# A change to a kernel

A Trainium2 kernel in raw Bass. Each change is traced through the code before it is run; then its result is given, and at the end why.

## The inputs

From the reference program:

~~~python
D_MODEL = 1024
BATCH = 1
SEQ = 256
DEPTH = 1
DEC_BATCH = 1
DEC_SEQ = 64
PAST_LEN = 512
CHUNK = 64
D_MIX = D_MODEL
GLA_HEADS = 4
GLA_WIDTH = D_MIX // 2
GLA_DV = GLA_WIDTH // GLA_HEADS
GLA_DK = GLA_DV // 2
GLA_KW = GLA_HEADS * GLA_DK
GATE_RANK = 16
GATE_TAU = 16.0
POOL_WIDTH = D_MIX - GLA_WIDTH
POOL_GROUPS = 4
POOL_GC = POOL_WIDTH // POOL_GROUPS
POOL_WINDOWS = (2, 4, 8, 16)
POOL_BUF = max(POOL_WINDOWS) - 1
SPLITS = (GLA_KW, 2 * GLA_KW, 2 * GLA_KW + GLA_WIDTH, 2 * GLA_KW + 2 * GLA_WIDTH,
          2 * GLA_KW + 2 * GLA_WIDTH + GATE_RANK)
D_IN = 2 * GLA_KW + 2 * GLA_WIDTH + GATE_RANK + POOL_WIDTH
N_MEM = 256
MEM_HEADS = 4
MEM_HD = D_MODEL // MEM_HEADS
N_EXPERTS = 32
TOP_K = 4
D_FF = D_MODEL
SWIGLU_ALPHA = 1.702
SWIGLU_LIMIT = 7.0
MOE_BLOCK = 128
EPS = 1e-6
kernel_name = "hymba_gla_pool_memxattn_moe_stream_step"
_drawn_inputs = setup_inputs
def setup_inputs(seed: int = 0) -> dict:
    key = jax.random.key(seed)
    ks = iter(jax.random.split(key, 40))
    f32 = jnp.float32
    def nrm(shape, s):
        return jax.random.normal(next(ks), shape, f32) * s
    def gain(n):
        return 1.0 + 0.05 * jax.random.normal(next(ks), (DEPTH, n), f32)
    return {
        "x_prompt": nrm((BATCH, SEQ, D_MODEL), 1.0),
        "x_sample": nrm((DEC_BATCH, DEC_SEQ, D_MODEL), 1.0),
        "mem_prompt": nrm((BATCH, N_MEM, D_MODEL), 1.0),
        "state_gla": nrm((DEPTH, DEC_BATCH, GLA_HEADS, GLA_DK, GLA_DV), 0.5),
        "state_pool": nrm((DEPTH, DEC_BATCH, POOL_BUF, POOL_WIDTH), 1.0),
        "cache_mem_k": nrm((DEPTH, DEC_BATCH, N_MEM, MEM_HEADS, MEM_HD), 1.0),
        "cache_mem_v": nrm((DEPTH, DEC_BATCH, N_MEM, MEM_HEADS, MEM_HD), 1.0),
        "norm_mix": gain(D_MODEL),
        "w_in": nrm((DEPTH, D_MODEL, D_IN), D_MODEL ** -0.5),
        "w_gate": nrm((DEPTH, GATE_RANK, GLA_KW), GATE_RANK ** -0.5),
        "b_gate": nrm((DEPTH, GLA_KW), 0.1),
        "gla_gain": gain(GLA_WIDTH),
        "pool_w": nrm((DEPTH, POOL_GROUPS, POOL_GC, POOL_GC), POOL_GC ** -0.5),
        "pool_scale": gain(POOL_WIDTH),
        "w_out": nrm((DEPTH, D_MIX, D_MODEL), D_MIX ** -0.5),
        "norm_mem_q": gain(D_MODEL),
        "norm_mem_kv": gain(D_MODEL),
        "w_mq": nrm((DEPTH, D_MODEL, D_MODEL), D_MODEL ** -0.5),
        "w_mk": nrm((DEPTH, D_MODEL, D_MODEL), D_MODEL ** -0.5),
        "w_mv": nrm((DEPTH, D_MODEL, D_MODEL), D_MODEL ** -0.5),
        "w_mo": nrm((DEPTH, D_MODEL, D_MODEL), D_MODEL ** -0.5),
        "norm_moe": gain(D_MODEL),
        "w_router": nrm((DEPTH, D_MODEL, N_EXPERTS), D_MODEL ** -0.5),
        "b_router": nrm((DEPTH, N_EXPERTS), 0.01),
        "w_up": nrm((DEPTH, N_EXPERTS, D_MODEL, 2 * D_FF), D_MODEL ** -0.5),
        "b_up": nrm((DEPTH, N_EXPERTS, 2 * D_FF), 0.01),
        "w_down": nrm((DEPTH, N_EXPERTS, D_FF, D_MODEL), D_FF ** -0.5),
        "b_down": nrm((DEPTH, N_EXPERTS, D_MODEL), 0.01),
        "norm_final": gain(D_MODEL)[0],
    }
def setup_inputs(seed=0):
    import zlib
    import numpy as np
    out = dict(_drawn_inputs(seed))
    spreads = {}
    factors = {'norm_mem_q': 2.783, 'b_up': 8.0, 'b_down': 8.0}
    for name, (base, spread) in spreads.items():
        noise = np.random.default_rng([zlib.crc32(name.encode()), seed]).standard_normal(out[name].shape)
        drawn = base * np.exp(spread * noise) if base else spread * noise
        out[name] = __import__('jax').numpy.asarray(drawn.astype(out[name].dtype))
    for name, factor in factors.items():
        out[name] = (out[name] * factor).astype(out[name].dtype)
    return out
~~~

## The kernel

This version passes the check below. Parts that the changes do not touch are left out, as marked.

~~~python
from contextlib import ExitStack, contextmanager
import concourse.bass as bass
from concourse import mybir
F32 = mybir.dt.float32
F32R = mybir.dt.float32r
I32 = mybir.dt.int32
ALU = mybir.AluOpType
ACT = mybir.ActivationFunctionType
AX = mybir.AxisListType
P = 128
D = 1024
KT = D // P
LP, LS = 256, 64
NT = LP + LS
TILES = [(0, 128), (128, 128), (256, 64)]
HEADS, DK, DV = 4, 64, 128
KW, GW = HEADS * DK, HEADS * DV
# ... lines 18 to 20 left out
POOL = 512
BUF = 15
UP_P, UP_S = BUF + LP, BUF + LS
UPAD = UP_P + UP_S
NMEM, AH, AHD = 256, 4, 256
E = 32
# ... lines 27 to 32 left out
COL = dict(q=0, k=KW, v=2 * KW, g=2 * KW + GW, r=2 * KW + 2 * GW, u=2 * KW + 2 * GW + RANK)
class Jobs:
    def __init__(self, table):
        self.job, self.order, count = {}, [], {"A": 0, "D": 0}
        for n, (name, last) in enumerate(table):
            count[last] += 1
            self.job[name] = (n, last, count[last])
            self.order.append((last, count[last]))
    def bank(self, name):
        return self.job[name][0] % 8
    def filled_at(self, name):
        return self.job[name][0] + 1
# ... lines 45 to 49 left out
def job_table():
# ... lines 51 to 53 left out
    t += [(f"KTp{i}", "A") for i in range(4)]
# ... lines 55 to 64 left out
    t += [("o0", "D"), ("o1", "D")]
    t += [(f"oT{i}", "D") for i in range(4)]
    t += [(f"out{i}", "D") for i in range(KT)]
    t += [(f"mq{i}", "D") for i in range(KT)] + [("rms1", "D")]
    t += [(f"s{i}", "A") for i in SCORES]
    t += [("PT4", "D"), ("PT0", "D"), ("PT1", "D"), ("PV4", "A"), ("PV0", "D"), ("PT2", "D"), ("PT3", "D"), ("PV1", "D")]
    t += [("aoT", "D"), ("PV2", "D"), ("PV3", "D")]
    t += [("mo0", "D"), ("mo1", "D")]
    for i in range(2, 7):
        t += [(f"mo{i}", "D"), (f"x2_{i - 2}", "A")]
    t += [("mo7", "D"), ("rpart", "A"), ("x2_5", "A"), ("x2_6", "A"), ("router", "D"), ("x2_7", "A")]
    t += [("rank", "D")]
    return t
def build(nc, a, o):
    J = Jobs(job_table())
    with ExitStack() as ctx:
        sems = {}
        def S(name):
            if name not in sems:
                sems[name] = ctx.enter_context(nc.semaphore(name))
            return sems[name]
# ... lines 86 to 97 left out
        def reg(at, n):
            return place(at, n, 0)
        def parts(at, n, k=KT):
            return place(at, n, 1).rearrange("p (k f) -> p k f", k=k)
        RA, RB0, RB1, RD, RP = 0, 16384, 24576, 32768, 40960
        upA = reg(RA, 16384).rearrange("p (k f) -> p k f", k=KT)
        upB = reg(RB0, 16384).rearrange("p (k f) -> p k f", k=KT)
        wdn = reg(RD, 8192).rearrange("p (k f) -> p k f", k=KT)
        wlast = reg(RA + 8192, 8192).rearrange("p (k f) -> p k f", k=KT)
        c = RP
        def take(n):
            nonlocal c
            r = reg(c, n); c += n
            return r
        ident, iota = take(128), take(128)
        OH_at = c
        tri, ones, below = take(128), take(128), take(128)
        bupT = take(E * 16).rearrange("p (e f) -> p e f", e=E)
        GT_at = c
        wr = take(KT * E).rearrange("p (k e) -> p k e", k=KT)
        gwr = take(KT * E).rearrange("p (k e) -> p k e", k=KT)
        vec = take(40)
        small = take(152)
        brout = take(E)
        g_mix, g_memq, g_memkv, g_moe = (vec[:, 8 * i:8 * i + 8] for i in range(4))
        g_gla, pscale = vec[:, 32:36], vec[:, 36:40]
        XT_at = c; xT = take(2560).rearrange("p (k t) -> p k t", k=KT)
        GX_at = c; take(2560)
        CAT_at = c; catT = take(2560).rearrange("p (k t) -> p k t", k=KT)
        SP_at = c
        upad = take(4 * UPAD).rearrange("p (g t) -> p g t", g=4)
        rstdb = take(NT)
        rT = take(NT)
        wgate = take(KW)
        wr_col = take(KT * 32).rearrange("p (k c) -> p k c", k=KT)
# ... lines 133 to 147 left out
        ms1, rs1, rs1p, rs1n = (small[:, 132 + 3 * i:135 + 3 * i] for i in range(4))
        xtok = reg(RB1, 3072).rearrange("p (i d) -> p i d", i=3)
        mem = reg(GX_at, 2048).rearrange("p (i d) -> p i d", i=2)
        memT = reg(RB1 + 5120, 2048).rearrange("p (k m) -> p k m", k=KT)
        memH, memL = parts(RB1 + 3072, 2048), parts(RB1 + 5120, 2048)
        mem0 = rstdb[:, 0:256]
        wmkH, wmkL = parts(RA, 8192), parts(RB0, 8192)
        wmvH, wmvL = parts(RA + 8192, 8192), parts(RD, 8192)
        qkH, qkL = parts(RD, 4096), parts(RA, 4096)
        vH, vL = parts(RD + 4096, 4096), parts(RA + 4096, 4096)
        gH, gL = parts(RD + 4096, 4096), parts(RA + 8192, 4096)
        uH, uL = parts(RD, 4096), parts(RA + 12288, 4096)
# ... lines 160 to 172 stand in the diff
        kT = reg(RB0 + 7552, 640).rearrange("p (r t) -> p r t", r=2)
        w_qk = reg(RA, 4096).rearrange("p (k f) -> p k f", k=KT)
        w_v = reg(RA + 4096, 4096).rearrange("p (k f) -> p k f", k=KT)
        w_g = reg(RA + 8192, 4096).rearrange("p (k f) -> p k f", k=KT)
        w_u = reg(RA + 12288, 4096).rearrange("p (k f) -> p k f", k=KT)
        la0 = reg(CAT_at, 768).rearrange("p (i f) -> p i f", i=3)
        la1 = reg(CAT_at + 768, 768).rearrange("p (i f) -> p i f", i=3)
        at = RA
        def takeA(n):
            nonlocal at
            r = reg(at, n); at += n
            return r
        bT = takeA(640).rearrange("p (r t) -> p r t", r=2)
        eb = takeA(640).rearrange("p (r t) -> p r t", r=2)
        enb = takeA(640).rearrange("p (r t) -> p r t", r=2)
        ebl = takeA(640).rearrange("p (r t) -> p r t", r=2)
        kdT = takeA(640).rearrange("p (r t) -> p r t", r=2)
        qdz = takeA(1280).rearrange("p (h t) -> p h t", h=4)
        klz = takeA(1280).rearrange("p (c f) -> p c f", c=5)
        AT = takeA(1536).rearrange("p (i h t) -> p i h t", i=3, h=4)
# ... lines 193 to 223 stand in the diff
        U = reg(XT_at, 1024)
        XG = U[:, 0:512]
        sg = U[:, 0:512].rearrange("p (k s) -> p k s", k=KT)
        glu = U[:, 512:1024].rearrange("p (k s) -> p k s", k=KT)
        lin = reg(XT_at + 1024, 512).rearrange("p (k s) -> p k s", k=KT)
        XTe = reg(XT_at + 1536, 512).rearrange("p (q h s) -> p q h s", q=4, h=2)
        lin_last = reg(XT_at + 1536, 512).rearrange("p (k s) -> p k s", k=KT)
        YH_at = XT_at + 2048
        YH = [place(YH_at, 512, 1), place(x_at, 512, 1)]
        Y, YL = reg(x_at + 512, 1024), place(x_at + 512, 1024, 1)
        OH = reg(OH_at, 384).rearrange("p (i s) -> p i s", i=3)
        GT = place(GT_at, NT, 1)
# ... lines 236 to 247 left out
        nfinal = reg(RB0, D)
        wide2 = reg(RB0 + D, 3 * D).rearrange("p (i d) -> p i d", i=3)
        gate_stack, bias_stack = YH[0][0:96, 0:NT], YL[0:96, :]
        filled, freed = S("bank_filled"), {"A": S("bank_read_by_act"), "D": S("bank_read_by_dve")}
        def took(eng, name):
            eng.wait_ge(filled, J.filled_at(name))
        def has(eng, name):
            last, n = J.freed_at(name)
            eng.wait_ge(freed[last], n)
# ... lines 257 to 263 left out
        def high(act, part, whole):
            return act.activation(part, whole, ACT.Copy)
        def low(dve, part, whole, upper):
            return dve.tensor_tensor(part, whole, upper.bitcast(F32), ALU.subtract)
        def product3(pe, out, lhs, rhs, start, stop):
            (lh, ll), (rh, rl) = lhs, rhs
            for n, (l_, r_) in enumerate(((lh, rl), (ll, rh), (lh, rh))):
                ins = pe.matmul(out, l_, r_, start=start and n == 0, stop=stop and n == 2)
            return ins
# ... lines 273 to 276 left out
        def bank(name, n=512, rows=P):
            return ps[0:rows, J.bank(name), 0:n]
# ... lines 279 to 306 left out
        def moe_sync(sp):
# ... lines 308 to 345 left out
            sp.wait_ge(S("v_out"), 16)
            sp.wait_ge(S("states_out"), 32)
            sp.wait_ge(S("hist_out"), 32)
# ... lines 349 to 378 left out
        def down_product(pe, w, k0, nk, rows=lin, at_bank=6):
            for k in range(k0, k0 + nk):
                for n_ in range(2):
                    ins = pe.matmul(ps[64 * n_:64 * n_ + 64, at_bank, :], rows[:, k, :],
# ... lines 383 to 512 left out
        def moe_act(act):
# ... lines 514 to 533 left out
            def one(e, h, pair, first, last):
# ... lines 535 to 552 left out
                if not first:
# ... lines 554 to 559 left out
                    behind = isinstance(e, int) and e >= E - 2
                    if not behind:
# ... lines 562 to 564 left out
                    if not behind:
# ... lines 566 to 602 left out
        def moe_dve(dve):
# ... lines 604 to 710 left out
            with overflowing(dve), dve.Fori(0, E) as e:
                for b in range(1, NBLK):
# ... lines 713 to 721 left out
                    if h == 1:
                        for i, (t0, rows) in enumerate(TILES):
                            dve.wait_ge(S("combine"), pair * 3 + 3 + i + 1)
                            dve.tensor_tensor(acc[0:rows, i, :], ps[0:rows, 4 - 2 * i:6 - 2 * i, :].rearrange("p b f -> p (b f)"),
                                              acc[0:rows, i, :], ALU.add).then_inc(S("combined"), 1)
# ... lines 727 to 743 left out
        def _(sp):
            def load(dst, src, name):
                sp.dma_start(dst, src).then_inc(S(name), 16)
            load(memT[:, 0:2, :], a["memT"][:, 0:2, :], "memT_in0")
            for k in range(4):
                load(wmk[:, k, :], a["w_mk"][:, k, :], f"wmk_in{k}")
                if k == 0:
                    load(memT[:, 2:8, :], a["memT"][:, 2:8, :], "memT_in1")
            for i in (2, 3):
                load(wmk[:, 2 * i:2 * i + 2, :], a["w_mk"][:, 2 * i:2 * i + 2, :], f"wmk_in{i + 2}")
            def load_wmv(i):
                load(wmv[:, 2 * i:2 * i + 2, :], a["w_mv"][:, 2 * i:2 * i + 2, :], f"wmv_in{i}")
            load_wmv(0)
            load_wmv(1)
            load(mem[:, :, :], a["mem_prompt"][0].rearrange("(i p) d -> p i d", p=P), "mem_in")
            load_wmv(2)
            load_wmv(3)
            load(xT[:, :, :], a["xT"], "xT_in")
            load(xtok[:, 0:2, :], a["x_prompt"][0].rearrange("(i p) d -> p i d", p=P), "x_in")
            load(xtok[0:LS, 2, :], a["x_sample"][0], "x_in")
            load(bupT, a["bupT"], "bup_in")
            sp.wait_ge(filled, J.filled_at("K3"))
            load(w_qk, a["w_qk"], "wqk_in")
            load(w_v, a["w_v"], "wv_in")
            sp.wait_ge(filled, J.filled_at("V3"))
            load(w_u, a["w_u"], "wu_in")
# ... lines 770 to 806 stand in the diff
            pool.memset(ident[:, :], 0.0).then_inc(S("const0"), 1)
            pool.memset(tri[:, :], 1.0 / 16.0).then_inc(S("const0"), 1)
            pool.memset(ones[:, :], 1.0).then_inc(S("const0"), 1)
            pool.memset(below[:, :], 1.0).then_inc(S("const0"), 1)
            pool.memset(small[:, :], 1.0).then_inc(S("const0"), 1)
            pool.wait_ge(S("const0"), 1)
            pool.affine_select(out=ident[:, :], in_=ident[:, :], compare_op=ALU.not_equal, fill=1.0, base=0,
                               pattern=[[-1, P]], channel_multiplier=1).then_inc(S("const1"), 1)
            pool.wait_ge(S("const0"), 5)
            pool.dma_start(wr_col, a["w_r"]).then_inc(S("gate_in"), 16)
            pool.dma_start(wgate[0:97, :], a["gate3"]).then_inc(S("gate_in"), 16)
            pool.affine_select(out=tri[:, :], in_=tri[:, :], compare_op=ALU.is_ge, fill=0.0, base=0,
                               pattern=[[1, P]], channel_multiplier=-1).then_inc(S("const2"), 1)
# ... lines 820 to 825 left out
            pool.memset(upad[:, :, 0:BUF], 0.0)
            pool.dma_start(wr, a["w_router"][0].rearrange("(k p) e -> p k e", p=P)).then_inc(S("router_in"), 16)
            pool.dma_start(brout, a["b_router"].broadcast_to([P, E])).then_inc(S("router_in"), 16)
            pool.dma_start(prev, a["prevT"]).then_inc(S("prev_in"), 16)
# ... lines 830 to 832 left out
            pool.dma_start(o["mem_v"][0, 0].rearrange("(i p) h d -> p i (h d)", p=P), Vp[:, :, :]).then_inc(S("v_out"), 16)
            pool.dma_start(Sbuf[4], a["state_gla"][0, 0].rearrange("(r h) d e -> (h d) r e", r=2)).then_inc(S("s0_in"), 16)
# ... lines 835 to 867 left out
            for g in range(4):
                sg_ = (s_a, s_b)[g % 2]
                for t0, n0, u0 in ((0, LP, BUF), (LP, LS, UP_P + BUF)):
# ... lines 871 to 878 left out
            pool.dma_start(o["gla_p"][0, 0].rearrange("(r h) d e -> (h d) r e", r=2), Sbuf[3]).then_inc(S("states_out"), 16)
            pool.dma_start(o["gla_s"][0, 0].rearrange("(r h) d e -> (h d) r e", r=2), Sbuf[5]).then_inc(S("states_out"), 16)
            pool.wait_ge(S("hist_copied"), 2)
            for i, name in enumerate(("pool_p", "pool_s")):
                pool.dma_start(o[name], hist[:, i]).then_inc(S("hist_out"), 16)
            has(pool, "router")
            pool.wait_ge(S("states_out"), 32)
# ... lines 886 to 896 left out
        def _(act):
            def free(ins, name):
                assert J.freed_at(name) == ("A", free.n + 1), name
# ... lines 900 to 906 left out
            def high_memory(w, wH, what, chunks):
                for i in chunks:
                    act.wait_ge(S(f"w{what}_in{i}"), 16)
                    high(act, wH[:, 2 * i:2 * i + 2, :], w[:, 2 * i:2 * i + 2, :]).then_inc(S(f"w{what}H"), 1)
            act.wait_ge(S("memT_in0"), 16)
            high_mem(1)
            for k in range(1, 4):
                act.wait_ge(S(f"wmk_in{k}"), 16)
                high(act, wmkH[:, k, :], wmk[:, k, :]).then_inc(S("wmkH"), 1)
# ... lines 916 to 918 left out
            for i in (2, 3):
                act.wait_ge(S(f"wmk_in{i + 2}"), 16)
                high(act, wmkH[:, 2 * i:2 * i + 2, :], wmk[:, 2 * i:2 * i + 2, :]).then_inc(S("wmkH"), 1)
# ... lines 922 to 935 left out
            for k in range(KT):
                act.activation(gxH[:, k, :], xT[:, k, :], ACT.Copy, scale=g_mix[:, k:k + 1]).then_inc(S("gx"), 1)
# ... lines 938 to 946 left out
            for i in range(4):
                took(act, f"K{i}")
# ... lines 949 to 952 left out
            for i in range(4):
                took(act, f"V{i}")
                free(act.activation(Vp[:, i // 2, 512 * (i % 2):512 * (i % 2) + 512], bank(f"V{i}"), ACT.Copy,
                                    scale=rsm[:, i // 2:i // 2 + 1]), f"V{i}")
            def high_in(name):
                for j, n in enumerate(split_at[name]):
                    _, w, wH, _, rows, cols = split[n - 1]
                    if name == "u":
                        took(act, ("q0", "q1", "k0", "k1")[j])
                    high(act, wH[:, rows, cols], w[:, rows, cols]).then_inc(S("w_inH"), 1)
            took(act, "V3")
            act.wait_ge(S("wqk_in"), 16)
            high_in("qk")
            for i in range(4):
                took(act, f"KTp{i}")
                free(act.activation(KTp[:, 2 * i:2 * i + 2, :].rearrange("p k m -> p (k m)"), bank(f"KTp{i}"),
                                    ACT.Copy), f"KTp{i}")
            act.wait_ge(S("wv_in"), 16)
            high_in("v")
            for j, (i0, ni, n) in enumerate(((0, 2, P), (2, 1, 64))):
                took(act, f"gate{j}")
# ... lines 974 to 984 left out
            for i, (t0, n) in enumerate(TILES):
                took(act, f"v{i}")
# ... lines 987 to 996 left out
            act.activation(upad[:, :, UP_P:UP_P + BUF], prev, ACT.Copy).then_inc(S("prev_copied"), 1)
            act.wait_ge(S("gla_zero"), 2)
            for c_ in range(5):
                i, r0 = c_ // 2, 64 * (c_ % 2)
                j = 0 if i < 2 else 1
                if c_ in (0, 4):
                    took(act, f"klT{j}")
                b = ps[r0:r0 + 64, J.bank(f"klT{j}"), 256 * (i % 2):256 * (i % 2) + 256]
                ins = act.activation(klz[r0:r0 + 64, c_, :], b, ACT.Copy)
                if c_ in (3, 4):
                    free(ins, f"klT{j}")
            has(act, "g3")
            act.activation(sgT_e, sgT_f, ACT.Sigmoid).then_inc(S("g_sigmoid"), 1)
            act.activation(small[:, 145:146], small[:, 146:147], ACT.Sqrt)
            for i in O_ORDER:
                n = TILES[i][1]
                has(act, f"o{i}")
                act.activation(osq[0:n, i, :], otok[0:n, i, :], ACT.Square).then_inc(S("o_sq"), 1)
            act.wait_ge(S("meansq"), 2)
            act.activation(small[:, 22:34], small[:, 22:34], ACT.Sqrt).then_inc(S("root"), 1)
            took(act, f"o{O_ORDER[-1]}")
# ... lines 1018 to 1025 stand in the diff
                has(act, name)
                high(act, catH[:, k, :], catT[:, k, :]).then_inc(S("catH"), 1)
            for i, t_end in enumerate((UP_P, UPAD)):
                act.activation(hist[:, i], upad[:, :, t_end - BUF:t_end], ACT.Copy).then_inc(S("hist_copied"), 1)
            for g in range(4):
                high_cat(4 + g, f"pool{g}")
            high_square(2)
            high_square(3)
            for h in range(4):
                high_cat(h, f"oT{h}")
            for k in range(KT):
                has(act, f"out{k}")
                act.activation(gxH[:, k, :], xT[:, k, :], ACT.Copy, scale=g_memq[:, k:k + 1]).then_inc(S("gx1"), 1)
# ... lines 1039 to 1045 left out
            for m, j in enumerate(SCORES):
                took(act, f"s{j}")
                act.wait_ge(S("score_max"), 2 * m + 2)
                for h2 in range(2):
                    dst = probs_s[:, h2, :] if j == SAMPLE else probs_p[:, j // 2, 2 * (j % 2) + h2, :]
# ... lines 1051 to 1056 left out
            took(act, "PV4")
            free(act.activation(ao_s, bank("PV4"), ACT.Copy), "PV4")
            def high_rows(h):
                took(act, f"PV{h}")
                act.activation(aoH[:, 2 * h:2 * h + 2, 0:LP], bank(f"PV{h}").rearrange("p (d l) -> p d l", d=2),
                               ACT.Copy).then_inc(S("aoH"), 1)
            high_rows(0)
            high_rows(1)
            took(act, "aoT")
            act.activation(sample_rows(aoH), bank("aoT").rearrange("p (g b l) -> p b g l", g=4, b=2), ACT.Copy).then_inc(S("aoH"), 1)
# ... lines 1067 to 1070 left out
            def tokens2(j):
                took(act, f"x2_{j}")
# ... lines 1073 to 1076 left out
            for k in range(KT):
                if 2 <= k < 7:
                    tokens2(k - 2)
                has(act, f"mo{k}")
                if k > 3:
                    act.wait_ge(S("sqsum2"), k - 3)
                act.activation(sq2[:, k % 3, :] if k else sq2_sum, xT[:, k, :], ACT.Square).then_inc(S("sq2"), 1)
            took(act, "rpart")
            free(act.activation(rpart, bank("rpart", NT), ACT.Copy), "rpart")
# ... lines 1086 to 1101 left out
        def _(dve):
            def free(ins, name):
                assert J.freed_at(name) == ("D", free.n + 1), (name, free.n)
# ... lines 1105 to 1114 left out
            def low_memory(w, wH, wL, what, i, n):
                dve.wait_ge(S(f"w{what}H"), n)
                low(dve, wL[:, 2 * i:2 * i + 2, :], w[:, 2 * i:2 * i + 2, :], wH[:, 2 * i:2 * i + 2, :]).then_inc(S(f"w{what}L"), 1)
            for k in range(1, 4):
                low_mem(k, k)
                dve.wait_ge(S("wmkH"), k)
                low(dve, wmkL[:, k, :], wmk[:, k, :], wmkH[:, k, :]).then_inc(S("wmkL"), 1)
# ... lines 1122 to 1142 left out
            def low_mix(k):
                dve.wait_ge(S("gx"), k + 1)
                dve.scalar_tensor_tensor(mixL[:, k, :], xT[:, k, :], g_mix[:, k:k + 1], gxH[:, k, :].bitcast(F32),
                                         ALU.mult, ALU.subtract).then_inc(S("gxL"), 1)
            def low_in(name, j):
                n = split_at[name][j]
                dve.wait_ge(S("w_inH"), n)
                _, w, wH, wL, rows, cols = split[n - 1]
                low(dve, wL[:, rows, cols], w[:, rows, cols], wH[:, rows, cols]).then_inc(S("w_inL"), 1)
            took(dve, "K3")
            for k in range(KT):
                low_mix(k)
            took(dve, "rms0")
            free(dve.tensor_copy(rstdb[:, :], bank("rms0", NT)), "rms0")
            has(dve, "rms0")
            took(dve, "r")
# ... lines 1159 to 1162 left out
            for j in range(2):
                low_in("qk", 2 + j)
                took(dve, f"q{j}")
# ... lines 1166 to 1169 left out
            for j, (i0, ni, n) in enumerate(((0, 2, P), (2, 1, 64))):
                took(dve, f"gate{j}")
                dve.tensor_scalar(la0[0:n, i0:i0 + ni, :].rearrange("p i f -> p (i f)"), bank(f"gate{j}", 256 * ni, n),
                                  0.0, None, ALU.min).then_inc(S("gate_min"), 1)
            for j in range(2):
                took(dve, f"k{j}")
# ... lines 1176 to 1182 left out
            for g in range(4):
                if g:
                    low_in("g", g - 1)
                took(dve, f"u{g}")
                b = bank(f"u{g}", NT)
                dve.tensor_tensor(upad[:, g, BUF:UP_P], b[:, 0:LP], rstdb[:, 0:LP], ALU.mult)
                free(dve.tensor_tensor(upad[:, g, UP_P + BUF:UPAD], b[:, LP:NT], rstdb[:, LP:NT], ALU.mult), f"u{g}")
            low_in("g", 3)
            for j in range(2):
                took(dve, f"cum{j}")
# ... lines 1193 to 1210 left out
            for g in range(4):
                took(dve, f"g{g}")
                free(dve.tensor_tensor(sgT[:, g, :], bank(f"g{g}", NT), rstdb[:, :], ALU.mult), f"g{g}")
            for i, (t0, n) in enumerate(TILES):
                took(dve, f"AT{i}")
# ... lines 1216 to 1219 left out
            for c_ in range(NCH):
                took(dve, f"ds{c_}")
                b = bank(f"ds{c_}", 256).rearrange("p (r f) -> p r f", r=2)
                src = {0: None, 1: Sbuf[0], 2: Sbuf[1], 3: Sbuf[2], 4: Sbuf[4]}[c_]
                dst = Sbuf[c_] if c_ < 4 else Sbuf[5]
# ... lines 1225 to 1240 left out
            def rows_out(i):
                n = TILES[i][1]
                took(dve, f"o{i}")
# ... lines 1244 to 1247 left out
            for g in range(4):
                took(dve, f"pool{g}")
                free(dve.tensor_scalar(catT[:, 4 + g, :], bank(f"pool{g}", NT), pscale[:, g:g + 1], None, ALU.mult),
                     f"pool{g}")
            rows_out(0)
            rows_out(1)
            for m, i in enumerate(O_ORDER):
                n = TILES[i][1]
                dve.wait_ge(S("o_sq"), m + 1)
                dve.tensor_reduce(sso[0:n, i, :], osq[0:n, i, :].rearrange("p (h e) -> p h e", h=4), AX.X,
                                  ALU.add).then_inc(S("o_sum"), 1)
            dve.wait_ge(S("o_sum"), 3)
# ... lines 1260 to 1266 stand in the diff
            dve.wait_ge(S("root"), 2)
            dve.reciprocal(small[:, 22:34], small[:, 22:34]).then_inc(S("rstd"), 1)
            dve.wait_ge(S("rstd"), 2)
            for i, (t0, n) in enumerate(TILES):
                v_ = otok[0:n, i, :].rearrange("p (h e) -> p h e", h=4)
                dve.tensor_tensor(v_, v_, rso[0:n, i, :].unsqueeze(2).broadcast_to([n, 4, DV]),
                                  ALU.mult).then_inc(S("o_norm"), 1)
            low_square(0, 4)
            low_square(1, 4)
            dve.wait_ge(S("silu"), 1)
            for h in range(5):
                if h < 4:
                    took(dve, f"oT{h}")
# ... lines 1280 to 1288 left out
            def low_queries(k):
                dve.wait_ge(S("gx1"), 2 * k + 1)
                dve.scalar_tensor_tensor(gxL[:, k, :], xT[:, k, :], g_memq[:, k:k + 1], gxH[:, k, :].bitcast(F32),
# ... lines 1292 to 1297 left out
            for k in range(KT):
                took(dve, f"out{k}")
# ... lines 1300 to 1309 left out
            for k in range(KT):
                took(dve, f"mq{k}")
                free(dve.tensor_copy(aqT[:, k, :], bank(f"mq{k}", NT)), f"mq{k}")
                if k in (1, 4, 7):
                    low_square(7 + k // 3)
            took(dve, "rms1")
# ... lines 1316 to 1322 left out
            def normalise(m):
# ... lines 1324 to 1328 left out
                for h2 in range(2):
                    v_ = probs_s[:, h2, :] if j == SAMPLE else probs_p[:, j // 2, 2 * (j % 2) + h2, :]
                    dve.tensor_scalar(v_, v_, rinv[:, c0 + h2:c0 + h2 + 1], None, ALU.mult).then_inc(S("probs"), 1)
            for m, j in enumerate(SCORES):
                took(dve, f"s{j}")
# ... lines 1334 to 1342 left out
            def turned(h):
                took(dve, f"PT{h}")
                dst = PTs.rearrange("p h i b l -> p (h i b l)") if h == 4 else PTp[:, h, :, :].rearrange("p i l -> p (i l)")
                free(dve.tensor_copy(dst, bank(f"PT{h}")), f"PT{h}")
            def low_rows(h, n):
                dve.wait_ge(S("aoH"), n)
                free(dve.tensor_tensor(aoL[:, 2 * h:2 * h + 2, 0:LP],
                                       bank(f"PV{h}").rearrange("p (d l) -> p d l", d=2), aoH[:, 2 * h:2 * h + 2, 0:LP].bitcast(F32),
# ... lines 1351 to 1360 left out
            dve.wait_ge(S("aoH"), 3)
            free(dve.tensor_tensor(sample_rows(aoL), bank("aoT").rearrange("p (g b l) -> p b g l", g=4, b=2),
                                   sample_rows(aoH).bitcast(F32), ALU.subtract), "aoT")
# ... lines 1364 to 1374 left out
            for k in range(KT):
                took(dve, f"mo{k}")
                free(dve.tensor_tensor(xT[:, k, :], bank(f"mo{k}", NT), xT[:, k, :], ALU.add), f"mo{k}")
                if k > 1:
                    dve.wait_ge(S("sq2"), k)
                    if k > 2:
                        dve.wait_ge(S("sqsum2"), k - 2)
                    dve.tensor_tensor(sq2_sum, sq2_sum, sq2[:, (k - 1) % 3, :], ALU.add).then_inc(S("sqsum2"), 1)
            took(dve, "router")
            router = bank("router", 3 * (E + 1)).rearrange("p (i c) -> p i c", i=3)
            dve.tensor_scalar(rs2[:, 0:2], router[:, 0:2, E], 1.0 / (32 * D), EPS, ALU.mult, ALU.add)
            dve.tensor_scalar(rs2[0:LS, 2:3], router[0:LS, 2, E:E + 1], 1.0 / (32 * D), EPS, ALU.mult,
# ... lines 1387 to 1390 left out
            for i, (t0, n) in enumerate(TILES):
                ins = dve.scalar_tensor_tensor(logit[0:n, i, :], router[0:n, i, 0:E],
                                               rs2[0:n, i:i + 1], brout[0:n, :], ALU.mult, ALU.add)
            free(ins, "router")
            has(dve, "router")
# ... lines 1396 to 1410 left out
            took(dve, "rank")
# ... lines 1412 to 1415 left out
        def _(pe):
            def begin(name):
                before = J.occupant_before(name)
                if before:
                    pe.wait_ge(freed[before[0]], before[1])
            def end(ins):
                ins.then_inc(filled, 1)
            def turn(name, pieces):
                begin(name)
                for c0, src, rows, cols in pieces:
                    ins = pe.transpose(ps[0:cols, J.bank(name), c0:c0 + rows], src, ident[0:rows, 0:rows])
                end(ins)
            def memory_product(what, wH, wL, sem):
                for j in range(4):
                    begin(f"{what}{j}")
                for k in range(KT):
# ... lines 1432 to 1441 left out
                    for j in range(4):
# ... lines 1443 to 1446 left out
                        ins = product3(pe, bank(f"{what}{j}"), (memH[:, k, m], memL[:, k, m]), (wH[:, k, f], wL[:, k, f]),
# ... lines 1448 to 1459 left out
            for k in range(KT):
                g = k % 3
                ins = pe.matmul(ps[32 * g:32 * g + 32, J.bank("r"), 0:NT], wr_col[:, k, :], xT[:, k, :], start=(k < 3),
# ... lines 1463 to 1465 left out
            for j in range(4):
                turn(f"KTp{j}", [(256 * kk + 128 * i, Kp[:, i, 128 * (2 * j + kk):128 * (2 * j + kk) + 128], P, P)
                                 for kk in range(2) for i in range(2)])
            def project3(name, part, cols, rows=P):
                wH, wL = {"qk": (qkH, qkL), "u": (uH, uL), "g": (gH, gL)}[part]
                begin(name)
                for k in range(KT):
                    ins = product3(pe, bank(name, NT, rows), (wH[:, k, cols], wL[:, k, cols]), (gxH[:, k, :], mixL[:, k, :]),
                                   k == 0, k == KT - 1)
                end(ins)
            pe.wait_ge(S("gxL"), 8)
# ... lines 1477 to 1480 left out
            for j, tiles in enumerate(((0, 1), (2,))):
                begin(f"gate{j}")
                for m, i in enumerate(tiles):
                    t0, n = TILES[i]
                    ins = pe.matmul(ps[0:n, J.bank(f"gate{j}"), 256 * m:256 * m + 256], rT[0:97, t0:t0 + n],
# ... lines 1486 to 1490 left out
            for i, (t0, n) in enumerate(TILES):
                begin(f"v{i}")
                for k in range(KT):
                    if i == 0 and k % 2 == 0:
                        pe.wait_ge(S("w_inL"), split_at["v"][k // 2])
                    ins = product3(pe, bank(f"v{i}", 512, n), (gxH[:, k, t0:t0 + n], mixL[:, k, t0:t0 + n]),
# ... lines 1497 to 1513 left out
            for j, tiles in enumerate(((0, 1), (2,))):
                begin(f"klT{j}")
                for m, i in enumerate(tiles):
                    t0, n = TILES[i]
                    for r_ in range(2):
                        ins = pe.transpose(ps[0:n, J.bank(f"klT{j}"), 256 * m + 128 * r_:256 * m + 128 * r_ + 128],
# ... lines 1520 to 1523 left out
            for i, (t0, n) in enumerate(TILES):
                begin(f"AT{i}")
                for h in range(4):
                    ins = pe.matmul(ps[0:n, J.bank(f"AT{i}"), n * h:n * h + n], kdT[:, h // 2, t0:t0 + n],
# ... lines 1528 to 1531 left out
            for c_ in range(NCH):
                i, n = c_ // 2, TILES[c_ // 2][1]
                begin(f"ds{c_}")
                for h in range(4):
                    r0, c0 = 64 * (h % 2), 128 * (h // 2)
                    ins = pe.matmul(ps[r0:r0 + 64, J.bank(f"ds{c_}"), c0:c0 + 128], klz[0:n, c_, 64 * h:64 * h + 64],
                                    vtok[0:n, i, 128 * h:128 * h + 128], start=True, stop=True)
                end(ins)
            def attended(i):
# ... lines 1541 to 1549 left out
                for h in range(4):
                    c0 = 128 * h
                    ins = pe.matmul(ps[0:n, J.bank(f"o{i}"), c0:c0 + 128], AT[0:n, i, h, 0:n], vtok[0:n, i, c0:c0 + 128],
                                    start=True, stop=False, skip_group_check=True)
                    for c_ in ((0, 1), (2, 3), (4,))[i]:
                        if c_ == 0:
                            continue
                        st = Sbuf[c_ - 1] if c_ < 4 else Sbuf[4]
                        r0 = 64 * (c_ % 2)
                        ins = pe.matmul(ps[r0:r0 + 64, J.bank(f"o{i}"), c0:c0 + 128], qdz[:, h, 64 * c_:64 * c_ + 64],
                                        st[:, h // 2, :], start=False, stop=True, skip_group_check=True)
                end(ins)
            attended(2)
            pe.wait_ge(S("pool_diff"), 8)
            pe.wait_ge(S("poolw_in"), 16)
            for g in range(4):
                begin(f"pool{g}")
                end(pe.matmul(bank(f"pool{g}", NT), poolw[:, g, :], invn[:, g, :], start=True, stop=True))
            attended(0)
            attended(1)
# ... lines 1570 to 1576 stand in the diff
            def pool_rows(k):
                if k % 2 == 0:
# ... lines 1579 to 1585 stand in the diff
                pool_rows(k)
            pe.wait_ge(S("o_norm"), 3)
            for h in range(4):
                turn(f"oT{h}", [(t0, otok[0:n, i, 128 * h:128 * h + 128], n, P) for i, (t0, n) in enumerate(TILES)])
            pool_rows(3).then_inc(S("pool_rows_used"), 1)
            has(pe, "oT3")
            for k in range(KT):
                pe.wait_ge(S("wsqL"), 1 + k // 2)
                if k == 4:
                    begin(f"out{k}")
                    pe.wait_ge(S("catL"), 8)
                elif k > 4:
                    begin(f"out{k}")
                if k >= 4:
                    square("out", k, k // 2, (catH, catL), range(4, 8), 4, None)
                for j in range(4):
                    if k == 0:
                        pe.wait_ge(S("catL"), j + 1)
                    ins = square("out", k, k // 2, (catH, catL), range(j, j + 1), None, 3)
                end(ins)
            for k in range(KT):
                pe.wait_ge(S("wsqL"), 5 + k // 2)
                begin(f"mq{k}")
                for j in range(KT):
                    if k == 0:
                        pe.wait_ge(S("gx1L"), j + 1)
                    ins = square("mq", k, 4 + k // 2, (gxH, gxL), range(j, j + 1), 0)
# ... lines 1613 to 1615 left out
            for r0, i, t0, n in ((0, 0, 0, P), (0, 1, P, P), (0, 2, LP, LS), (LS, 2, LP, LS)):
                ins = pe.matmul(ps[r0:r0 + n, J.bank("rms1"), i:i + 1], sq1[:, 0, t0:t0 + n], ones[:, 0:1],
                                start=True, stop=True)
            end(ins)
            for j in SCORES:
                begin(f"s{j}")
                has(pe, "mq7" if j not in (0, 2) else "mq3")
                if j == SAMPLE:
                    pe.wait_ge(S("ks_in"), 16)
                    for h2 in range(2):
                        for d_ in range(2):
                            for half in range(2):
                                k = 4 * half + 2 * h2 + d_
                                ins = pe.matmul(ps[64 * half:64 * half + 64, J.bank(f"s{j}"), 256 * h2:256 * h2 + 256],
                                                aqT[:, k, LP:NT], KTs[:, k, :], start=(d_ == 0), stop=(d_ == 1))
                else:
                    for h2 in range(2):
                        for d_ in range(2):
                            k = 4 * (j % 2) + 2 * h2 + d_
                            ins = pe.matmul(bank(f"s{j}")[:, 256 * h2:256 * h2 + 256], aqT[:, k, P * (j // 2):P * (j // 2) + P],
                                            KTp[:, k, :], start=(d_ == 0), stop=(d_ == 1))
                end(ins)
            def turn_probs(h):
                turn(f"PT{h}", [(256 * i + 128 * l, probs_p[:, l, h, 128 * i:128 * i + 128], P, P)
# ... lines 1640 to 1650 left out
            turn("PT4", [(256 * h + 128 * i, probs_s[:, h, 128 * i:128 * i + 128], P, P) for h in range(2) for i in range(2)])
# ... lines 1652 to 1654 left out
            has(pe, "PT4")
            pe.wait_ge(S("vs_in"), 16)
            for h2 in range(2):
                for i in range(2):
                    for half in range(2):
                        c0 = 512 * half + 256 * h2
                        ins = pe.matmul(ps[64 * half:64 * half + 64, J.bank("PV4"), 256 * h2:256 * h2 + 256],
                                        PTs[:, h2, i, half, :], Vs[:, i, c0:c0 + 256], start=(i == 0), stop=(i == 1))
# ... lines 1663 to 1669 left out
            turn("aoT", [(128 * g, ao_s[:, 128 * g:128 * g + 128], P, P) for g in range(4)])
# ... lines 1671 to 1673 left out
            def tokens2(j):
                has(pe, f"mo{j}")
                begin(f"x2_{j}")
                for i, (t0, n) in enumerate(TILES):
                    ins = pe.transpose(ps[0:n, J.bank(f"x2_{j}"), 128 * i:128 * i + 128], xT[:, j, t0:t0 + n], ident[:, :])
                end(ins)
            for k in range(KT):
                pe.wait_ge(S("wsqL"), 9 + k // 2)
                begin(f"mo{k}")
                if k < 7:
                    for h in range(4):
                        if k == 0:
                            has(pe, f"PV{h}")
                        ins = square("mo", k, 8 + k // 2, (aoH, aoL), range(2 * h, 2 * h + 2), 0)
# ... lines 1688 to 1691 left out
                square("mo", k, 8 + k // 2, (aoH, aoL), range(4), 0)
                has(pe, "mo6")
                pe.wait_ge(S("gwr"), 6)
                begin("rpart")
                part = [ps[32 * g:32 * g + 32, J.bank("rpart"), 0:NT] for g in range(4)]
                for j in range(7):
                    pe.matmul(part[j % 3], gwr[:, j, :], xT[:, j, :], start=(j < 3), stop=(j in (4, 5)))
                end(square("mo", k, 8 + k // 2, (aoH, aoL), range(4, KT), 0))
            pe.wait_ge(S("sqsum2"), 6)
            pe.matmul(part[3], ones[:, 0:32], sq2_sum, start=True, stop=False)
            has(pe, "mo7")
            pe.matmul(part[0], gwr[:, 7, :], xT[:, 7, :], start=False, stop=True)
            pe.wait_ge(S("sq2"), KT)
            end(pe.matmul(part[3], ones[:, 0:32], sq2[:, 1, :], start=False, stop=True))
            tokens2(5)
            tokens2(6)
            has(pe, "rpart")
            begin("router")
            for i, (t0, n) in enumerate(TILES):
                ins = pe.matmul(ps[0:n, J.bank("router"), (E + 1) * i:(E + 1) * (i + 1)], rpart[:, t0:t0 + n], fold,
# ... lines 1712 to 1716 left out
            for i in range(3):
                for j in range(i + 1):
                    m = TILES[j][1]
                    lhs = below16[0:m, :] if j == i else ones16[0:m, :]
                    ins = pe.matmul(ps[:, J.bank("rank"), E * i:E * i + E], lhs, sel[0:m, j, :], start=(j == 0),
# ... lines 1722 to 1724 left out
IN = ["x_prompt", "x_sample", "mem_prompt", "state_gla", "state_pool", "cache_mem_k", "cache_mem_v", "norm_mix",
      "w_in", "w_gate", "b_gate", "gla_gain", "pool_w", "pool_scale", "w_out", "norm_mem_q", "norm_mem_kv", "w_mq",
      "w_mk", "w_mv", "w_mo", "norm_moe", "w_router", "b_router", "w_up", "b_up", "w_down", "b_down", "norm_final"]
OUT = [("y_p", (1, LP, D)), ("y_s", (1, LS, D)), ("gla_p", (1, 1, HEADS, DK, DV)), ("pool_p", (P, 4, BUF)),
       ("mem_k", (1, 1, NMEM, AH, AHD)), ("mem_v", (1, 1, NMEM, AH, AHD)), ("gla_s", (1, 1, HEADS, DK, DV)),
       ("pool_s", (P, 4, BUF))]
PLAIN = ["x_prompt", "x_sample", "mem_prompt", "state_gla", "cache_mem_v", "pool_w", "w_router", "b_router",
         "b_down", "norm_final"]
def kernel(**inputs):
# ... lines 1734 to 1745 left out
    parts = {name: (COL[name], n) for name, n in (("v", GW), ("u", POOL), ("g", GW))}
    parts["qk"] = (COL["q"], 2 * KW)
# ... lines 1748 to 1750 left out
    for name, (c0, n) in parts.items():
# ... lines 1752 to 1754 left out
    for name in ("w_out", "w_mq", "w_mo"):
# ... lines 1756 to 1761 left out
    placed["prevT"] = x["state_pool"][0, 0].reshape(BUF, 4, P).transpose(2, 1, 0)
# ... lines 1763 to 1768 left out
    placed["KTs"] = rows_in(x["cache_mem_k"][0, 0].reshape(NMEM, D).T)
# ... lines 1770 to 1778 left out
    for name in ("pool_p", "pool_s"):
        got[name] = np.ascontiguousarray(got[name].transpose(2, 1, 0)).reshape(1, 1, BUF, POOL)
    return tuple(got[name] for name, _ in OUT)
~~~

## The check

Each version is built for the chip and then run in the instruction-level simulator with its race detector on. The run must end, and the outputs must be finite and agree with the reference within bounds. A version can fail by a data race, a semaphore race, a deadlock, NaN or inf, wrong values, a read of memory that it has not written, or a refusal by the build. The simulator fills memory that was never written with NaN and refuses most reads of bytes that still belong to an earlier tile.

## Change 1, to the kernel above

~~~diff
--- before.py
+++ after.py
@@ -160,13 +160,13 @@
         mixL = parts(RB0, 2560)
         Vp = reg(RB1, 2048).rearrange("p (i d) -> p i d", i=2)
         Kp = reg(CAT_at, 2048).rearrange("p (i d) -> p i d", i=2)
-        KTp = reg(RB1 + 3072, 2048).rearrange("p (k m) -> p k m", k=KT)
-        Vs = reg(RB1 + 5120, 2048).rearrange("p (i d) -> p i d", i=2)
-        Sbuf = [reg(RB1 + 2048 + 256 * i, 256) for i in range(4)] + [reg(RB1 + 7168 + 256 * i, 256) for i in range(3)]
+        KTp = reg(RB1 + 4096, 2048).rearrange("p (k m) -> p k m", k=KT)
+        Vs = reg(RB1 + 2048, 2048).rearrange("p (i d) -> p i d", i=2)
+        Sbuf = [reg(RB0 + 2560 + 256 * i, 256) for i in range(6)]
         Sbuf = [s.rearrange("p (r e) -> p r e", r=2) for s in Sbuf]
         wmk = reg(RB0, 8192).rearrange("p (k f) -> p k f", k=KT)
         wmv = reg(RD, 8192).rearrange("p (k f) -> p k f", k=KT)
-        KTs = reg(RB0 + 2048, 2048).rearrange("p (k m) -> p k m", k=KT)
+        KTs = reg(RB1 + 6144, 2048).rearrange("p (k m) -> p k m", k=KT)
         sgT = reg(RB0 + 4096, 1280).rearrange("p (g t) -> p g t", g=4)
         vtok = reg(RB0 + 5376, 1536).rearrange("p (i d) -> p i d", i=3)
         qT = reg(RB0 + 6912, 640).rearrange("p (r t) -> p r t", r=2)
@@ -193,31 +193,33 @@
         assert at <= 8192
         otok = reg(RA + 8192, 1536).rearrange("p (i d) -> p i d", i=3)
         osq = reg(RA + 9728, 1536).rearrange("p (i d) -> p i d", i=3)
-        hist = reg(RA + 11264, 8 * BUF).rearrange("p (i g t) -> p i g t", i=2, g=4)
+        hist = reg(RA + 12160, 8 * BUF).rearrange("p (i g t) -> p i g t", i=2, g=4)
         s_a = reg(RA + 12288, 4 * UPAD).rearrange("p (g t) -> p g t", g=4)
         s_b = reg(RA + 12288 + 4 * UPAD, 4 * UPAD).rearrange("p (g t) -> p g t", g=4)
         invn = reg(RA + 12288 + 8 * UPAD, 4 * NT).rearrange("p (g t) -> p g t", g=4)
         poolw = reg(GX_at, 512).rearrange("p (g f) -> p g f", g=4)
-        prev = reg(RB1 + 7168 + 512, 4 * BUF).rearrange("p (g t) -> p g t", g=4)
+        prev = take(4 * BUF).rearrange("p (g t) -> p g t", g=4)
         rT_diag = reg(CAT_at + 2048, 384).rearrange("p (i t) -> p i t", i=3)
         sgT_f = reg(RB0 + 4096, 1280)
         sgT_e = reg(RA + 9728, 1280)
         sq1 = reg(SP_at, 2560).rearrange("p (k t) -> p k t", k=KT)
-        rpart = reg(RA + 6656, NT)
+        rpart = reg(RA + 10752, NT)
         below16, ones16 = (reg(GT_at + 64 + 64 * i, 64).bitcast(mybir.dt.bfloat16) for i in range(2))
-        sq2 = reg(RA + 6976, 3 * NT).rearrange("p (k t) -> p k t", k=3)
+        sq2 = reg(RA + 11072, 3 * NT).rearrange("p (k t) -> p k t", k=3)
         aqT = reg(RB0 + 4096, 2560).rearrange("p (k t) -> p k t", k=KT)
-        probs_p = reg(RB0, 2048).rearrange("p (l h m) -> p l h m", l=2, h=4)
+        probs_p = reg(CAT_at, 2048).rearrange("p (l h m) -> p l h m", l=2, h=4)
         probs_s = reg(RB0 + 6656, 512).rearrange("p (h m) -> p h m", h=2)
-        ao_s = reg(RB0 + 7168, 512)
-        PTs = reg(RB0 + 7680, 512).rearrange("p (h i b l) -> p h i b l", h=2, i=2, b=2)
+        ao_s = reg(SP_at + 2048, 512)
+        PTs = reg(CAT_at + 2048, 512).rearrange("p (h i b l) -> p h i b l", h=2, i=2, b=2)
         PTp = reg(SP_at, 2048).rearrange("p (h i l) -> p h i l", h=4, i=2)
-        wsq = reg(RD, 8192).rearrange("p (c k f) -> p c k f", c=4, k=KT)
-        wsqH = [parts(RA + w, 2048) for w in (0, 2048, 12288, 14336)]
-        wsqL = [parts(RD + 2048 * c_, 2048) for c_ in range(4)]
+        sq_at = [RD + 2048 * c_ for c_ in range(4)] * 2 + [RA, RD, RA + 12288, RD + 4096]
+        sq_high = [RA + w for w in (0, 2048, 12288, 14336)] * 2 + [w + 2048 for w in sq_at[8:]]
+        wsq = [reg(w, 2048).rearrange("p (k f) -> p k f", k=KT) for w in sq_at]
+        wsqL, wsqH = [parts(w, 2048) for w in sq_at], [parts(w, 2048) for w in sq_high]
+        sq_behind = [None] * 4 + [f"out{2 * i + 1}" for i in range(4)] + ["mq3", "mq3", "mq7", "mq7"]
         catH, catL = parts(RA + 4096, 2560), parts(CAT_at, 2560)
         gxH, gxL = parts(GX_at, 2560), parts(RA + 8192, 2560)
-        aoH, aoL = gxH, catH
+        aoH, aoL = gxH, gxL
         Hm = reg(GX_at, 3072).rearrange("p (i d) -> p i d", i=3)
         acc = reg(GX_at + 3072, 3072).rearrange("p (i d) -> p i d", i=3)
         x_at = GX_at + 6144
@@ -770,37 +772,53 @@
             load(w_g, a["w_g"], "wg_in")
             has(sp, "V3")
             load(Vs[:, :, :], a["cache_mem_v"][0, 0].rearrange("(i p) h d -> p i (h d)", p=P), "vs_in")
+            load(KTs, a["KTs"], "ks_in")
             sp.wait_ge(filled, J.filled_at("g3"))
             load(poolw, a["pool_w"][0].rearrange("g c d -> c g d"), "poolw_in")
-            load(KTs, a["KTs"], "ks_in")
-            for i in range(4):
-                load(wsq[:, i], a["w_out"][i], f"wsq_in{i}")
+            def load_square(g):
+                w = a[("w_out", "w_mq", "w_mo")[g // 4]]
+                load(wsq[g], w[g % 4], f"wsq_in{g % 4}")
             def load_up0(i):
                 load(upA[:, 2 * i:2 * i + 2, :], up_src(0)[:, 2 * i:2 * i + 2, :], f"upA_in{i}")
-            has(sp, "oT3")
-            sp.wait_ge(S("hist_out"), 32)
-            for i in range(4):
-                has(sp, f"out{2 * i + 1}")
-                load(wsq[:, i], a["w_mq"][i], f"wsq_in{i}")
-            for i in range(4):
-                has(sp, f"mq{2 * i + 1}")
-                load(wsq[:, i], a["w_mo"][i], f"wsq_in{i}")
-            load_up0(2)
-            has(sp, "PV3")
-            sp.wait_ge(S("v_out"), 16)
-            sp.wait_ge(S("states_out"), 32)
-            for i in range(4):
+            def load_up1(i):
                 load(upB[:, 2 * i:2 * i + 2, :], up_src(1)[:, 2 * i:2 * i + 2, :], f"upB_in{i}")
             def load_down0(i):
                 load(wdn[:, 4 * i:4 * i + 4, :], down_src(0)[:, 4 * i:4 * i + 4, :], f"down_in{i}")
-            has(sp, "mo3")
+            def behind(name):
+                sp.wait_ge(filled, J.filled_at(name))
+            for g in range(4):
+                load_square(g)
+            behind("o1")
+            sp.wait_ge(S("states_out"), 32)
+            load_up1(0)
+            for g in range(4, 8):
+                has(sp, f"out{2 * (g - 4) + 1}")
+                load_square(g)
+            load_up0(1)
+            behind("mq1")
+            load_square(8)
+            load_square(9)
+            behind("mq5")
+            load_square(10)
+            load_square(11)
+            behind("s3")
+            load_up1(3)
+            behind("PT4")
+            load_up1(1)
+            behind("PV3")
+            sp.wait_ge(S("v_out"), 16)
+            load_up1(2)
+            behind("mo1")
             load_up0(0)
+            behind("mo3")
             load_down0(0)
-            has(sp, "mo7")
+            behind("mo5")
             load_up0(3)
-            sp.wait_ge(filled, J.filled_at("router"))
-            load_up0(1)
+            behind("mo7")
             load_down0(1)
+            behind("router")
+            sp.wait_ge(S("hist_out"), 32)
+            load_up0(2)
             moe_sync(sp)
         @block.gpsimd
         def _(pool):
@@ -1018,8 +1036,8 @@
             def high_square(g, rows=KT):
                 act.wait_ge(S(f"wsq_in{g % 4}"), (g // 4 + 1) * 16)
                 if g >= 4:
-                    took(act, f"{('out', 'mq', 'mo')[g // 4 - 1]}{2 * (g % 4) + 1}")
-                high(act, wsqH[g % 4][:, 0:rows], wsq[:, g % 4, 0:rows]).then_inc(S("wsqH"), 1)
+                    took(act, sq_behind[g])
+                high(act, wsqH[g][:, 0:rows], wsq[g][:, 0:rows]).then_inc(S("wsqH"), 1)
             high_square(0, 4)
             high_square(1, 4)
             def high_cat(k, name):
@@ -1260,7 +1278,7 @@
             dve.tensor_scalar(small[:, 22:34], small[:, 10:22], 1.0 / DV, EPS, ALU.mult, ALU.add).then_inc(S("meansq"), 1)
             def low_square(g, rows=KT):
                 dve.wait_ge(S("wsqH"), g + 1)
-                low(dve, wsqL[g % 4][:, 0:rows], wsq[:, g % 4, 0:rows], wsqH[g % 4][:, 0:rows]).then_inc(S("wsqL"), 1)
+                low(dve, wsqL[g][:, 0:rows], wsq[g][:, 0:rows], wsqH[g][:, 0:rows]).then_inc(S("wsqL"), 1)
             def low_cat(k, n):
                 dve.wait_ge(S("catH"), n)
                 low(dve, catL[:, k, :], catT[:, k, :], catH[:, k, :]).then_inc(S("catL"), 1)
@@ -1570,7 +1588,7 @@
             def square(name, k, g, x, js, start=None, stop=KT - 1):
                 for j in js:
                     cols = slice(128 * (k % 2), 128 * (k % 2) + 128)
-                    ins = product3(pe, bank(f"{name}{k}", NT), (wsqH[g % 4][:, j, cols], wsqL[g % 4][:, j, cols]),
+                    ins = product3(pe, bank(f"{name}{k}", NT), (wsqH[g][:, j, cols], wsqL[g][:, j, cols]),
                                    (x[0][:, j, :], x[1][:, j, :]), j == start, j == stop)
                 return ins
             has(pe, "pool3")
@@ -1579,7 +1597,7 @@
                     pe.wait_ge(S(f"wsq_in{k // 2}"), 16)
                 begin(f"out{k}")
                 for j in range(4, 8):
-                    ins = pe.matmul(bank(f"out{k}", NT), wsq[:, k // 2, j, 128 * (k % 2):128 * (k % 2) + 128],
+                    ins = pe.matmul(bank(f"out{k}", NT), wsq[k // 2][:, j, 128 * (k % 2):128 * (k % 2) + 128],
                                     catT[:, j, :], start=(j == 4), stop=False)
                 return ins
             for k in range(3):
~~~

### Trace

1. Hunks in order.
 - Moves: `KTp` to RB1+4096, `Vs` to RB1+2048, six `Sbuf` at RB0+2560, `KTs` to RB1+6144.
 - `hist` to RA+12160, `prev` to a fresh `take(60)`, `rpart` RA+10752, `sq2` RA+11072, `probs_p` CAT_at, `ao_s` SP_at+2048, `PTs` CAT_at+2048, `aoL` on `gxL`.
 - `wsq`, `wsqL`, `wsqH` become lists of 12; `sq_behind` is new.
 - SP: new load order, with `behind` waiting on `filled`; semaphores `wsq_in0..3`, `upA_in*`, `upB_in*`, `down_in*`.
 - ACT, DVE, PE: index `g` in place of `g % 4`.

2. RB0 in words: `mixL` 0..2560, `Sbuf` 2560..4096, `sgT` from 4096; no overlap. The printed indices are Sbuf[0..5], and six exist. `wmkL` lay over RB0 until K3 was filled. The Sbuf[4] load sits behind the DMA out of `Vp`; its wait is left out, but V comes after K on PE. `load_up1(0)` covers RB0..4096 after `behind("o1")` (O order 2, 0, 1) and `states_out` 32, so state reads by PE and by DMA are over. Closed.

3. RB1: `Vp` 0..2048, `Vs` 2048..4096, `KTp` 4096..6144, `KTs` 6144..8192; disjoint. `memH` 3072..5120 and `memL` 5120..7168 are read by PE until V3. `Vs` and `KTs` load after `has(sp, "V3")`, and ACT writes `KTp` after `took(act, "V3")`. `Vs` also covers `xtok[:, 2]`, whose readers are in left-out lines, so that part stays open. `load_up1(3)` takes 4096..8192 after s3; the order `SCORES` is left out. `load_up1(2)` follows PV3 and `v_out`. `load_up1(1)` covers `aqT` and `probs_s`, last read by the scores and PT4; PE issues PT4 after all scores and completes matmuls in program order, as the Trainium skill's TensorE page states. Closed but for the left-out lines.

4. `prev` and space. Takes: 256+384+512+256+256+40+152+32 = 1888; `xT`, GX and CAT add 7680, giving 9568; upad 1400, rstdb 320, rT 320, wgate 256, wr_col 256 give 12120; prev gives 12180. With RP, 53140 words = 212560 bytes, under about 208 KiB, if lines 133 to 147 take nothing. The arena's own size is left out. `Y` already reaches GX_at+7680, word 53088, so the growth past that is 52 words. `sq1` may cover the first 8 words of `prev`, but ACT copied `prev` into `upad` far earlier, and the chain from `prev_copied` through Pool, `pool_diff`, PE's pool matmuls and DVE back to ACT orders the two.

5. CAT and SP moves. `probs_p` and `PTs` lie over `catL`, read by out0..7. ACT writes `probs_p` after `took(s_j)`, later on PE than out7. `ao_s` lies in the tail of `sq1`; it is written after PV4, later than rms1. Closed.

6. RA moves. `gxL` ends at 10752, `rpart` 10752..11072, `sq2` 11072..12032, `hist` 12160..12280, `s_a` 12288. `aoL` on `gxL` is written after PV, later than mq7's reads. `load_up0(1)` covers 4096..8192 once out7 is freed; `catH` (4096..6656) is then finished, as is `AT`. `load_up0(2)` follows router filled and `hist_out` 32. Closed.

7. Square storage, groups 8 to 11.
 - Group 8: raw RA replaces wsqH[4], behind mq1; high RA+2048 replaces wsqH[5], took mq3.
 - Group 9: raw RD replaces wsqL[4], behind mq1; high RD+2048 replaces wsqL[5], took mq3.
 - Groups 10 and 11: RA+12288 and RD+4096 behind mq5, highs after mq7.
 - Then mo1 frees RA..4096, mo3 RD..4096, mo5 RA+12288.., mo7 RD+4096.. . Each matches the load placed there. No data hazard.

8. Does the later issue of squares close a cycle? SP waits on states_out, out, mq, s3, PT4, PV3, mo, router in PE order; no earlier stage needs a later load. mq3 and mq7 fill without ACT's high of groups 8 to 11. No deadlock in printed lines.

9. Square semaphores. `load_square(g)` increments `wsq_in{g % 4}`; `high_square(g)` waits for `(g // 4 + 1) * 16`. Are two loads on one semaphore ever in flight?
 - Before, group 8+i waited on `has(sp, mq{2*i+1})`, and mq{2i+1} needs `wsqL` at 5+i, so load 4+i had been seen by ACT.
 - Load 8: mq1 needs wsqL 5, group 4 done, `wsq_in0` seen at 32. Closed.
 - Load 9: mq1 proves group 4 only, while `wsq_in1` belongs to group 5. mq0 also needs gx1L 8, and DVE's place for `low_square(5)` is in left-out lines, which might order it. Open.
 - Load 10: mq5 needs wsqL 7, group 6 done. Closed.
 - Load 11 on `wsq_in3`: mq5 proves groups 0..6. Group 7 needs ACT's wait `wsq_in3 >= 32`.

10. Can anything printed order group 7 before mq5 is filled? `low_square(7)` is the first `7 + k // 3`, in DVE's mq loop at k=1, after the free of mq1. mq5 sits in out5's bank, so `begin("mq5")` needs only out5 freed, not any mq freed. gx1L 8 needs ACT's gx1 for k=7, which follows `has(act, "out7")` directly. ACT's `high_square(7)` is in left-out lines; it also needs load 7, issued only after out7 is freed. If it stands after that activation, nothing makes mq5 wait for it.

11. Consequence. Load 7 is issued once out7 is freed; mq0..mq5 can run on groups 4, 5, 6 meanwhile. `behind("mq5")` then issues load 11 on `wsq_in3` with ACT's wait for 32 possibly still pending. The value can go from 16 to 32 through a mixture of loads 7 and 11. The Trainium skill's DMA page says exactly this: two DMAs in flight on one semaphore let a wait pass before the earlier one has landed, and completion is not FIFO per issuing engine. SP queue order therefore does not close it. The kernel elsewhere gives some chunks waited on separately their own names, such as `wmk_in{k}`.

12. Correction to step 7: its data hazards close only if each wait on `wsq_in` means its own load; group 7's might not.

13. Operands: the copies and subtracts keep their engines and dtypes; the moved buffers stay in SBUF. No new build rule is touched.

14. Weighing. Placement closes where printed. The fault that remains is the pairing of two loads behind one mq wait: load 11 against ACT's wait for load 7 on `wsq_in3`, and perhaps load 9 on `wsq_in1`. The forecast is a semaphore race, softened by left-out ACT lines and by not knowing whether the detector treats one DMA queue as ordered.

Verdict before the run: it fails with a semaphore race (chance of passing: 42 in 100).

### Result

The version failed with a semaphore race.

~~~text
SemaphoreRace: SP (I-105) increments semaphore 129:wsq_in3 from 32 to 48 and is not ordered after Activation (I-660)'s wait for it >= 32, which can be met by SP (I-98) (incremented it to 32) and also by this update: on hardware the wait may pass after either.
~~~

## Trying a fix

Step 11 found this fault: I-105 is SP's `load_square(11)`, raising `wsq_in3` from 32 to 48; I-98 is load 7, raising it to 32; Activation's I-660 is the wait for 32 in `high_square(7)`. The cure tried is for SP first to wait for `wsqH` 8; load 9, which step 9 left open, gets a wait for `wsqH` 6 as a precaution.

~~~diff
--- before.py
+++ after.py
@@ -798,7 +798,9 @@
             behind("mq1")
             load_square(8)
+            sp.wait_ge(S("wsqH"), 6)
             load_square(9)
             behind("mq5")
             load_square(10)
+            sp.wait_ge(S("wsqH"), 8)
             load_square(11)
             behind("s3")
~~~

ACT raises `wsqH` to 6 and 8 only after its waits in `high_square(5)` and `high_square(7)`, so with these waits loads 9 and 11 are ordered after them. Loads 8 and 10 already follow groups 4 and 6 through `wsqL`. The old waits on mq3 and mq7 implied these counts too, so no cycle is expected. No space or semaphore is added. What remains is a second fault in the moved buffers or in left-out lines, hidden so far by this race. Chance of passing: 77 in 100.

The patched version passed the check.

The pass confirms that the race on `wsq_in3` is gone; the patched version was not run on a chip. The wait for `wsqH` 8 cures it. The wait for 6 at load 9 is only a precaution, and no run tested it alone. SP now holds loads 9 and 11, and the loads after each in its program, until ACT's high copies of groups 5 and 7 have completed. `behind("mq6")` and `behind("mq2")`, which need `wsqL` 8 and 6, could serve instead.

## Why change 1 failed

Where a wait counts a DMA load's increment, an increment that it did not count must be ordered after that wait or after the increments that it counted. The Trainium skill's DMA page gives the ground: with two loads in flight on one semaphore, a wait can pass before the first has landed. Before the change, `has(sp, "mq7")` supplied the order, since `mq7` needs `wsqL` 8. On a chip ACT could split bytes in `wsq[7]` that the `w_mq` load has not yet replaced; not run.

The trace in hindsight. The forecast was right, and steps 9 to 11 decided it. The placement of `high_square(7)` in step 10 rested on left-out ACT lines; the message settles that it is not ordered before load 11. It also settles the doubt about the detector for this pair: SP's queue order does not order the increments of loads 7 and 11 for that wait. The failed run issued load 9 on `wsq_in1` without its new wait, and its report named only load 11, so that pair was likely ordered already. Step 3's `xtok` doubt and the `SCORES` order rested on left-out lines, as did step 4's writer of `sq1`; the patched version keeps those placements and passes.

To carry over. When a DMA load is issued earlier behind a weaker wait, recount which consumer wait on its shared semaphore the new gate proves to have passed; if it proves neither that the previous load's wait has passed nor that the previous load has completed, the two loads can both meet that wait.
